# A change to a kernel

A Trainium2 kernel in raw Bass. Each change is traced through the code before it is run; then its result is given, and at the end why.

## The inputs

From the reference program:

~~~python
D_MODEL = 1024
BATCH = 1
SEQ = 256
DEPTH = 2
PLE_DIM = 256
N_NORMS = 6
EPS = 1e-6
D_RNN = 1024
N_RNN_BLOCKS = 16
RNN_BLOCK = D_RNN // N_RNN_BLOCKS
CONV_WIDTH = 4
LRU_C = 8.0
N_DIFF_HEADS = 8
DIFF_HEAD_DIM = 64
DIFF_V_DIM = 2 * DIFF_HEAD_DIM
D_QK = N_DIFF_HEADS * 2 * DIFF_HEAD_DIM
D_ATTN = N_DIFF_HEADS * DIFF_V_DIM
ROPE_THETA = 10000.0
Q_BLOCK = 128
D_FF = 3584
N_EXPERTS = 8
TOP_K = 2
N_DENSE_LAYERS = (DEPTH + 1) // 2
N_MOE_LAYERS = DEPTH // 2
D_IN = 2 * D_RNN + 2 * D_QK + D_ATTN + 2 * D_MODEL
SPLIT_POINTS = (D_RNN, 2 * D_RNN, 2 * D_RNN + D_QK, 2 * D_RNN + 2 * D_QK,
                2 * D_RNN + 2 * D_QK + D_ATTN, 2 * D_RNN + 2 * D_QK + D_ATTN + D_MODEL)
kernel_name = 'hybrid_rglru_diffattn_moe_block'
~~~

The reference program's inputs, by name, type and shape:

~~~text
x: float32 [1, 256, 1024]
p: float32 [2, 1, 256, 256]
positions: int32 [1, 256]
norm_g: float32 [2, 6, 1024]
w_in: float32 [2, 1024, 7168]
conv_w: float32 [2, 4, 1024]
conv_b: float32 [2, 1024]
lru_wa: float32 [2, 16, 64, 64]
lru_ba: float32 [2, 1024]
lru_wx: float32 [2, 16, 64, 64]
lru_bx: float32 [2, 1024]
lru_lam: float32 [2, 1024]
diff_lambda: float32 [2, 4, 64]
subln_g: float32 [2, 128]
w_proj_a: float32 [2, 1024, 1024]
w_proj_b: float32 [2, 1024, 1024]
w_out: float32 [2, 1024, 1024]
ffn_w_gate: float32 [1, 1024, 3584]
ffn_w_up: float32 [1, 1024, 3584]
ffn_w_down: float32 [1, 3584, 1024]
router_w: float32 [1, 1024, 8]
moe_w_gate: float32 [1, 8, 1024, 3584]
moe_w_up: float32 [1, 8, 1024, 3584]
moe_w_down: float32 [1, 8, 3584, 1024]
ple_w_proj: float32 [2, 256, 1024]
ple_w_gate: float32 [2, 1024, 1024]
~~~

## The kernel

This version passes the check below. Parts that the changes do not touch are left out, as marked.

~~~python
import math
from contextlib import ExitStack
import numpy as np
import concourse.bass as bass
from concourse import mybir
ALU = mybir.AluOpType
ACT = mybir.ActivationFunctionType
AX = mybir.AxisListType
F32 = mybir.dt.float32
F32R = mybir.dt.float32r
I32 = mybir.dt.int32
P = 128
D = 1024
SEQ = 256
DEPTH = 2
KT = D // P
# ... lines 17 to 23 left out
D_FF = 3584
FT = D_FF // P
# ... lines 26 to 30 left out
CH = 2048
RAW = 6
HC = CH // 2
SPL = 3
# ... lines 35 to 38 left out
FFN0 = PP0 + 1
GATE0 = FFN0 + FFN
# ... lines 41 to 55 left out
assert FFN % RAW == 0 and FFN % SPL == 0
def bass_hybrid_rglru_diffattn_moe(nc, x, p, positions, norm_g, w_in, conv_w, conv_b, lru_wa, lru_ba, lru_wx,
# ... lines 58 to 61 left out
    with ctx:
        base0 = 16512
        cursor = [base0]
        def at(name, off, shape, dt=F32):
            return nc.alloc_sbuf_tensor_at(name, shape, dt, offset=off)
# ... lines 67 to 72 left out
        first = cursor[0]
        whi = [keep(f"whi{i}", [P, CH], F32R) for i in range(SPL)]
        wlo = [keep(f"wlo{i}", [P, CH], F32R) for i in range(SPL)]
        X = keep("X", [P, BLK, D])
# ... lines 77 to 80 left out
        BEFORE = keep("BEFORE", [P, P])
        IOTA = keep("IOTA", [P, P])
        MASK = keep("MASK", [P, SEQ])
        COS = keep("COS", [P, SEQ])
        SIN = keep("SIN", [P, SEQ])
        V1 = keep("V1", [P, 98])
        V2 = keep("V2", [P, P])
        SPLAM = keep("SPLAM", [P, DEPTH * KT])
        GSUB = keep("GSUB", [P, DEPTH])
        NLAM = keep("NLAM", [P, DEPTH])
        EPSC = keep("EPSC", [P, 1])
        RW = keep("RW", [P, KT, EXPERTS])
        SQJ = keep("SQJ", [P, 512])
        RINV = keep("RINV", [P, SEQ])
        STAT = keep("STAT", [P, 24])
        JUNK = keep("JUNK", [P, 1])
        SM = keep("SM", [P, 144])
        RT = keep("RT", [P, 14, BLK, EXPERTS])
        AMX = keep("AMX", [P, 2, 4])
        ASUM = keep("ASUM", [P, 2, 4])
        AR = keep("AR", [P, 2, 4])
        JR = keep("JR", [P, BLK, MAX_JOBS + 1])
        JINFO = keep("JINFO", [P, 5], I32)
        def beside(off, phase):
            return off + (first + phase - off) % LANE
        arena = beside(cursor[0], MOVING)
        KB = 1024
        end = 229344
# ... lines 109 to 114 stand in the diff
        o_bd = o_rin + 8 * KB + LANE
        BD = at("BD", o_bd, [P, 2, KT, P])
        YAH = at("YAH", o_rin, [P, KT, SEQ], F32R)
        YAL = at("YAL", o_bd, [P, KT, SEQ], F32R)
        o_rt = o_bd + 8 * KB
        T2 = at("T2", o_rt, [P, KT, SEQ])
        IG = at("IG", o_rt + 8 * KB, [P, KT, SEQ])
        SC = at("SC", o_bd, [P, 2, 3 * SEQ])
        WT = at("WT", o_rt, [P, 2, 3 * P])
        OSQ = at("OSQ", o_rt + 8 * KB, [P, 2, SEQ])
        o_gel = o_rt + 16 * KB
        GEL = at("GEL", o_gel, [P, KT, SEQ])
        SGB = at("SGB", o_gel, [P, BLK, D])
        U = at("U", o_gel, [P, KT, SEQ])
        SQ = at("SQ", o_gel, [P, KT, SEQ])
        o_q = o_gel + 8 * KB
        Q = at("Q", o_q, [P, KT, SEQ])
        K = at("K", o_q + 8 * KB, [P, KT, SEQ])
        V = at("V", o_q + 16 * KB, [P, BLK, D])
        o_sga = o_q + 24 * KB
        SGA = at("SGA", o_sga, [P, BLK, D])
        QT = at("QT", o_sga, [P, 3, 2, SEQ])
        QW = at("QW", o_rin, [P, 4, 2, SEQ])
        COSR = at("COSR", o_sga + 6 * KB, [P, SEQ])
        SINR = at("SINR", o_sga + 7 * KB, [P, SEQ])
        top = o_sga + 8 * KB
# ... lines 141 to 144 left out
        YBH, YBL = HH, HL
        FH = at("FH", a1, [P, FT, SEQ], F32R)
        FL = at("FL", a1 + 28 * KB, [P, FT, SEQ], F32R)
        FS = at("FS", a1 + 56 * KB, [P, 2, 512])
        FA = at("FA", a1 + 60 * KB, [P, 2, 512])
# ... lines 150 to 152 left out
        GROW = (at("GROW0", o_q, [P, D]), at("GROW1", a1 + 56 * KB, [P, D]), at("GROW2", o_q + 8 * KB, [P, D]),
                at("GROW3", o_q, [P, D]), at("GROW4", a0 + 12 * KB, [P, D]), at("GROW5", o_q + 8 * KB, [P, D]))
        ZG = (at("ZG0", o_q + 4 * KB, [P, D]), at("ZG1", a1 + 60 * KB, [P, D]), at("ZG2", o_q + 12 * KB, [P, D]),
              at("ZG3", o_q + 4 * KB, [P, D]), at("ZG4", a0 + 52 * KB, [P, D]), at("ZG5", o_q + 12 * KB, [P, D]))
        ZGB = {2: at("ZGB2", o_q + 16 * KB, [P, D]), 5: at("ZGB5", o_sga, [P, D])}
        SQR = (at("SQR0", o_q + 20 * KB, [P, 256]), at("SQR1", o_sga + 4 * KB, [P, 256]))
        Z = (at("Z0", o_q, [P, BLK, D]), at("Z1", a0 + 16 * KB, [P, BLK, D]))
# ... lines 160 to 166 left out
        ATH = at("ATH", a1 + 8 * KB, [P, FT, TOKENS], F32R)
        ATL = at("ATL", a1 + 22 * KB, [P, FT, TOKENS], F32R)
        o_m = a0 + 52 * KB
        FACC = at("FACC", o_q, [P, BLK, D])
        FTWO = at("FTWO", a0, [P, BLK, D])
        XROW = at("XROW", a0 + 8 * KB, [P, D])
# ... lines 173 to 191 left out
        PLACE = at("PLACE", o_l + 512, [P, 5, BLK, EXPERTS])
# ... lines 193 to 213 left out
        B = [ctx.enter_context(nc.psum_tensor(f"bank{i}", [P, 512], F32)) for i in range(8)]
        def sem(name):
            return ctx.enter_context(nc.semaphore(name))
# ... lines 217 to 219 left out
        s_pe = sem("s_pe")
# ... lines 221 to 269 left out
        s_hr = sem("s_hr")
        s_os = sem("s_os")
        s_yf = sem("s_yf")
        s_ybh = sem("s_ybh")
        s_yb = sem("s_yb")
        s_m = sem("s_m")
        s_hrc = sem("s_hrc")
        s_b0 = sem("s_b0")
        s_pv = sem("s_pv")
        s_mt = sem("s_mt")
        s_mh = sem("s_mh")
        s_ml = sem("s_ml")
        s_z = sem("s_z")
        s_zq = sem("s_zq")
        s_zd = sem("s_zd")
        s_zh = sem("s_zh")
        s_zb = sem("s_zb")
        s_zs = sem("s_zs")
        s_zp = sem("s_zp")
        s_xn = sem("s_xn")
        s_xq = sem("s_xq")
        s_xb = sem("s_xb")
        s_xs = sem("s_xs")
        s_tp = sem("s_tp")
        s_hf = sem("s_hf")
        s_hh = sem("s_hh")
        s_hl = sem("s_hl")
        f_g = sem("f_g")
        f_u = sem("f_u")
        f_s = sem("f_s")
        f_a = sem("f_a")
        f_h = sem("f_h")
        f_l = sem("f_l")
        s_ph = sem("s_ph")
        s_pl = sem("s_pl")
        s_pp = sem("s_pp")
        s_pz = sem("s_pz")
        s_pg = sem("s_pg")
        r_lg = sem("r_lg")
        r_d = sem("r_d")
        r_e = sem("r_e")
        r_sel = sem("r_sel")
        r_rk = sem("r_rk")
        r_j = sem("r_j")
        r_ht = sem("r_ht")
        r_x = sem("r_x")
        r_t = sem("r_t")
        m_s = sem("m_s")
        m_d = sem("m_d")
        m_t0 = sem("m_t0")
        m_g = sem("m_g")
        m_gh = sem("m_gh")
        m_gl = sem("m_gl")
        m_y = sem("m_y")
        m_yd = sem("m_yd")
        m_no = sem("m_no")
        m_lz = sem("m_lz")
        m_hd = sem("m_hd")
# ... lines 328 to 353 left out
            return 2 * ((c - 12) // 2 if c < 16 else (c - 20) // 2 + 2) + blk
        def first_block(layer, c):
            return 10 * layer + unit(c, 0) // 2 + 1
        def by_scalar(c):
            return 4 <= c < 16
        def rows(w):
            return w.rearrange("(k p) n -> p k n", p=P)
        def straight(bank):
            return bank[:, :].rearrange("p (n a) -> p a n", a=2)
        def by_halves(row):
            return row.rearrange("p (a n) -> p a n", a=2)
        def half(h):
            return slice(512 * h, 512 * h + 512)
        def order(n, b, h):
            return 2 * b + h + 1 if n in (1, 4) else 2 * h + b + 1
        def zcount(n, b, h):
            return 4 * n + order(n, b, h)
        def xcount(n, b, h):
            return 4 * n + 2 * b + h + 1
        def pcount(n, b, h):
            return {2: 0, 4: 5, 5: 9}[n] + order(n, b, h)
        def part(q):
            return slice(512 + 256 * q, 768 + 256 * q)
        def hcount(m, b, h):
            return 4 * (m if m < 4 else m - 1) + (2 * h + b + 1 if m in (0, 3) else 2 * b + h + 1)
        def tcount(m, b, h):
# ... lines 380 to 385 stand in the diff
        T_BANK = (((4, 6), (5, 7)), ((2, 3), (2, 3)), ((2, 3), (2, 3)), ((6, 7), (2, 3)), ((2, 3), (2, 3)),
                  ((6, 7), (2, 3)))
        ROW_BANK = (7, 1)
        TURN_BANK = (3, 7)
        @block.sync
        def _(sp):
            def load(b, jobs, src, k):
                if isinstance(jobs, int) and b + FFN * jobs < RAW:
                    pass
                else:
                    sp.wait_ge(s_lo, 2 * (b - RAW + 1) + 2 * FFN * jobs)
                sp.dma_start(raw[b % RAW][:, :].rearrange("p (k n) -> p k n", k=k), src).then_inc(s_w[b % RAW], 16)
            def mixer(layer):
                b = BASE[layer]
                wi = rows(w_in[layer])
                for c in range(28):
                    if layer == 0 and c == 1:
                        sp.wait_ge(s_ld1, 16 * N_LD1)
                    if layer == 0 and c == 2:
                        sp.dma_start(DL[:, :, :],
                                     diff_lambda.rearrange("l j d -> (l j) d").partition_broadcast(P)).then_inc(s_ld2, 16)
                        sp.dma_start(PT[:, :, :], p.rearrange("l b (k t) d -> t (l b k) d", t=P)).then_inc(s_ld2, 16)
                        sp.dma_start(RW[:, :, :], rows(router_w[0])).then_inc(s_ld2, 16)
                    if by_tokens(c):
                        col, kk = GROUP[c // 4] * D + (c % 4 // 2) * 512, 4 * (c % 2)
                        load(b + c, 0, wi[:, kk:kk + 4, col:col + 512], 4)
# ... lines 412 to 423 left out
            def expert(jobs, e):
                wg, wu, wd = (w[0, bass.ds(e, 1)].rearrange("a (k p) n -> p (a k) n", p=P)
                              for w in (moe_w_gate, moe_w_up, moe_w_down))
                for g in range(3):
                    for n, w in enumerate((wg, wu)):
                        for h in range(4):
                            load(MOE0 + 8 * g + 4 * n + h, jobs, w[:, 2 * h:2 * h + 2, 1024 * g:1024 * g + 1024], 2)
                for n, w in enumerate((wg, wu)):
# ... lines 432 to 435 left out
            for blk in range(BLK):
                sp.dma_start(X[:, blk, :], x[0, P * blk:P * blk + P, :]).then_inc(s_ldx[blk], 16)
# ... lines 438 to 442 left out
            for s in range(2):
                load(FFN0 + 2 * s, 0, gate[:, :, 256 * s:256 * s + 256], 8)
                load(FFN0 + 2 * s + 1, 0, up[:, :, 256 * s:256 * s + 256], 8)
            with sp.Fori(0, 2) as it:
                for s in range(2, 8):
                    for n, w in enumerate((gate, up)):
                        b = FFN0 + 2 * s + n
                        sp.wait_ge(s_lo, 2 * (b - RAW + 1) + 24 * it)
                        sp.dma_start(raw[b % RAW][:, :].rearrange("p (k n) -> p k n", k=8),
                                     w[:, :, bass.ds(it * 1536 + 256 * s, 256)]).then_inc(s_w[b % RAW], 16)
            for d in range(14):
                load(FFN0 + GU + d, 0, rows(ffn_w_down[0])[:, 2 * d:2 * d + 2, :], 2)
# ... lines 455 to 466 left out
            for blk in range(BLK):
                for h in range(2):
                    sp.wait_ge(s_xn, xcount(5, blk, h))
                    sp.dma_start(out[0, P * blk:P * blk + P, half(h)], X[:, blk, half(h)]).then_inc(s_out, 16)
            sp.wait_ge(s_out, 64)
        @block.gpsimd
        def _(pool):
# ... lines 474 to 487 left out
            for n, (row, fill) in enumerate(((96, -1.0), (64, 1.0), (32, -1.0))):
# ... lines 489 to 495 left out
            def gates(layer):
                for kind, w in enumerate((lru_wa, lru_wx)):
# ... lines 498 to 518 left out
            pool.wait_ge(f_l, FT // 2)
            gain_row(GROW[1], 0, 3, s_g)
            pool.wait_ge(s_pe, 2 * (FFN0 + FFN))
            gain_row(GROW[2], 0, 5, s_g)
            pool.wait_ge(s_pe, 2 * (GATE0 + 2))
# ... lines 524 to 571 left out
            for b in range(BLK):
                for c, dst in enumerate((FACC, FTWO)):
# ... lines 574 to 584 left out
        def _(act):
            chain = [0]
            def link(ins):
                chain[0] += 1
                ins.then_inc(s_ac, 1)
                act.wait_ge(s_ac, chain[0])
# ... lines 591 to 603 left out
            def hi(b, jobs=0, parts=range(2)):
                act.wait_ge(s_w[b % RAW], 16 * (b // RAW + 1) + 16 * (FFN // RAW) * jobs)
                for e in parts:
                    if not (isinstance(jobs, int) and b + FFN * jobs < SPL):
                        act.wait_ge(s_pe, 2 * (b - SPL) + e + 1 + 2 * FFN * jobs)
                    r = slice(HC * e, HC * e + HC)
                    nc.scalar.activation(whi[b % SPL][:, r], raw[b % RAW][:, r], ACT.Copy).then_inc(s_hi, 1)
# ... lines 611 to 619 left out
            def square_z(n, b, h):
                if n in (0, 3):
                    if b == 0:
                        act.wait_ge(s_z, (1 if n == 0 else 8) + h)
                    else:
                        act.wait_ge(s_pe, 2 * (BASE[n // 3] + 36 + 2 * h + 2))
                    square(B[Z_BANK[b][h]][:, :], ssz(b, h), s_zq)
                elif n == 1:
                    if (b, h) == (1, 1):
                        act.wait_ge(s_pe, 2 * (FFN0 + FFN))
# ... lines 630 to 645 left out
            def square_x(m, b):
                for h in range(2):
# ... lines 648 to 651 left out
                    square(X[:, b, half(h)], ssx(b, h), s_xq)
# ... lines 653 to 657 left out
            def gained(m, b, h, dst, s):
                layer, n = m // 3, 2 * (m % 3)
                act.wait_ge(s_tp, tcount(m, b, h))
                bank = B[T_BANK[m][b][h]]
                for i in range(4):
                    t = 4 * h + i
                    ins = nc.scalar.activation(dst[:, t, P * b:P * b + P], bank[:, P * i:P * i + P], ACT.Copy,
                                               scale=gcol(layer, n, t))
                ins.then_inc(s, 1)
            def high(m, b, h):
                gained(m, b, h, HH, s_hh)
# ... lines 669 to 684 left out
            for b in range(1, SPL):
# ... lines 686 to 702 left out
            def bank2(n):
                return B[n][:, :].rearrange("p (t s) -> p t s", t=2)
            def gate_functions(layer, j):
                for t in (2 * j, 2 * j + 1):
                    act.wait_ge(s_gt, KT * layer + t + 1)
                    bank = B[3 if t % 2 == 0 else 7]
                    col = layer * KT + t
                    link(nc.scalar.activation(T2[:, t, :], bank[:, 0:SEQ], ACT.Sigmoid, bias=V2[:, 80 + col:81 + col]))
                    nc.scalar.activation(IG[:, t, :], bank[:, SEQ:], ACT.Sigmoid, bias=V2[:, 96 + col:97 + col])
# ... lines 712 to 720 left out
            def evict(layer, c, blk):
                if blk == 0:
                    act.wait_ge(s_b0, first_block(layer, c))
                else:
                    act.wait_ge(s_pe, 2 * (BASE[layer] + c + 1))
# ... lines 726 to 745 left out
            def mixer(layer):
                b = BASE[layer]
                for c in range(MIX - 4):
                    if c in (13, 15, 21, 23, 25, 27):
                        evict(layer, c, 0)
                    if c < 35:
                        hi(b + c + SPL)
# ... lines 753 to 756 left out
                    if 4 <= c < 12:
# ... lines 758 to 761 left out
                        nc.scalar.activation(QT[:, i % 3, :, :], bank2(c % 3), ACT.Copy).then_inc(s_eva, 1)
                    elif c == 20:
                        act.wait_ge(s_evd, evd(layer, 19))
                        nc.scalar.activation(GEL[:, :, :], GEL[:, :, :], ACT.Gelu_apprx_tanh).then_inc(s_ge, 1)
                    elif c == 22:
# ... lines 767 to 814 left out
                    if c == 35:
# ... lines 816 to 818 left out
                        hi(b + c + SPL)
# ... lines 820 to 822 left out
            def embed(layer, b, h):
                if (b, h) == (1, 1):
                    act.wait_ge(s_pe, 2 * ((PP0, PLEP1)[layer] + 1))
                else:
                    act.wait_ge(s_pz, 3 * layer + 2 * b + h + 1)
                nc.scalar.activation(by_halves(PP[layer][:, b, half(h)]), straight(B[PP_BANK[b][h]]),
                                     ACT.Copy).then_inc(s_pp, 1)
            def gate_part(layer, jobs, q):
                if q == 0:
                    act.wait_ge(s_zh, layer + 1)
                else:
                    act.wait_ge(s_pe, 2 * ((MOE0 if layer else GATE0) + 4) + 2 * FFN * jobs)
# ... lines 835 to 837 left out
            def gate(layer, jobs, b, h):
# ... lines 839 to 841 left out
                else:
                    act.wait_ge(s_pe, 2 * ((MOE0 if layer else GATE0) + 2 * h + 2) + 2 * FFN * jobs)
# ... lines 844 to 854 left out
            hi(FFN0)
# ... lines 856 to 863 left out
            hi(FFN0 + 1)
# ... lines 865 to 870 left out
            hi(FFN0 + 2)
            def dense(s, b, it):
                for n in range(2):
                    nb = b + n + SPL
                    act.wait_ge(s_w[nb % RAW], 16 * (nb // RAW + 1) + 32 * it)
                    for e in range(2):
                        act.wait_ge(s_pe, 2 * (b + n) + e + 1 + 24 * it)
                        r = slice(HC * e, HC * e + HC)
                        nc.scalar.activation(whi[nb % SPL][:, r], raw[nb % RAW][:, r], ACT.Copy).then_inc(s_hi, 1)
                q = (b - FFN0) // 2 % 2
                act.wait_ge(f_g, s + 3)
                nc.scalar.activation(FS[:, q, :], FS[:, q, :], ACT.Silu).then_inc(f_s, 1)
                act.wait_ge(f_a, s + 3)
                nc.scalar.activation(FH[:, bass.ds(2 * s, 2), :] if not isinstance(s, int) else pair(FH, s),
                                     FA[:, q, :].rearrange("p (t s) -> p t s", t=2), ACT.Copy).then_inc(f_h, 1)
            for s in range(2):
                dense(s, FFN0 + 2 * s, 0)
            with act.Fori(0, 2) as it:
                nc.scalar.activation(JUNK[:, :], EPSC[:, :], ACT.Silu)
                for q in range(2, 8):
                    dense(6 * it + q, FFN0 + 2 * q, it)
            for d in range(12):
                if d == 8:
                    table(ACT.Sqrt)
                hi(FFN0 + GU + d + SPL)
# ... lines 896 to 977 left out
            def job(j, last):
                nc.scalar.activation(JUNK[:, :], EPSC[:, :], ACT.Silu)
                for c in range(FFN):
                    if c == FFN - 1:
                        act.wait_ge(s_pe, 2 * (MOE0 + FFN) + 2 * FFN * j)
# ... lines 983 to 987 left out
                    if not last or c < FFN - 1:
                        hi(MOE0 + c + SPL, j)
# ... lines 990 to 1041 left out
        def _(dve):
# ... lines 1043 to 1047 left out
            def link(ins):
                dve.wait_ge(s_dc, mark(ins))
# ... lines 1050 to 1052 left out
            def bank2(n):
                return B[n][:, :].rearrange("p (t s) -> p t s", t=2)
# ... lines 1055 to 1057 left out
            def lo_half(b, e, jobs=0):
                dve.wait_ge(s_hi, 2 * b + e + 1 + 2 * FFN * jobs)
                r = slice(HC * e, HC * e + HC)
                v.tensor_tensor(wlo[b % SPL][:, r], raw[b % RAW][:, r], whi[b % SPL][:, r].bitcast(F32),
                                ALU.subtract).then_inc(s_lo, 1)
            for s, n in ((f_g, 2), (f_a, 2), (m_a, 2), (m_tl, 1)):
# ... lines 1064 to 1067 left out
            def rest(m, b, h):
                layer, n = m // 3, 2 * (m % 3)
                dve.wait_ge(s_hh, hcount(m, b, h))
                bank = B[T_BANK[m][b][h]]
                for i in range(4):
                    t = 4 * h + i
                    ins = v.scalar_tensor_tensor(out=HL[:, t, P * b:P * b + P], in0=bank[:, P * i:P * i + P],
                                                 scalar=gcol(layer, n, t), in1=HH[:, t, P * b:P * b + P].bitcast(F32),
# ... lines 1076 to 1092 left out
            def inverse_row(i, bank):
                dve.wait_ge(s_rt, i)
                link(v.tensor_copy(RINV[:, :], B[bank][:, 0:SEQ]))
# ... lines 1096 to 1112 left out
            def add_half(n, b, h):
                src = ZGB[n] if b == 1 and n in ZGB else ZG[n]
                dve.wait_ge(s_dc, last_g[b][h])
                v.scalar_tensor_tensor(out=X[:, b, half(h)], in0=src[:, half(h)], scalar=stat(RZ, b),
                                       in1=X[:, b, half(h)], op0=ALU.mult, op1=ALU.add).then_inc(s_xn, 1)
# ... lines 1118 to 1121 left out
            def scaled(dst, src):
                return v.tensor_tensor(dst, src, RINV[:, :].unsqueeze(1).to_broadcast([P, 2, SEQ]), ALU.mult)
            def convolve(layer, j):
                link(scaled(RIN[:, 2 * j:2 * j + 2, 3:], bank2(j % 3)))
# ... lines 1126 to 1201 left out
            def normalise_heads(layer, g):
                dve.wait_ge(s_hr, 2 * layer + g + 1)
                for i in (4 * g, 4 * g + 2):
                    o = OALL[:, i:i + 2, :]
                    ins = v.scalar_tensor_tensor(out=o, in0=o, scalar=GSUB[:, layer:layer + 1], in1=bank2(4 + i // 2),
# ... lines 1207 to 1232 left out
            def gated(layer, c, blk):
# ... lines 1234 to 1237 left out
                else:
                    dve.wait_ge(s_pe, 2 * (BASE[layer] + c + 1))
# ... lines 1240 to 1246 left out
            def merged_low(layer, h, blk):
                dve.wait_ge(s_mh, 4 * layer + 2 * h + blk + 1)
                r = (slice(None), slice(4 * h, 4 * h + 4), slice(P * blk, P * blk + P))
# ... lines 1250 to 1253 left out
            def mixer(layer):
                b = BASE[layer]
                for c in range(MIX - 4):
# ... lines 1257 to 1260 left out
                    if c < 35:
                        lo(b + c + SPL)
                    if c == 0:
                        inverse_row(2 * layer + 1, 3)
# ... lines 1265 to 1276 left out
                    if 16 <= c < 20:
                        if c == 16:
                            dve.wait_ge(s_bl, KT * (layer + 1))
                        scaled(pair(GEL, c - 16), bank2(c % 3)).then_inc(s_evd, 1)
# ... lines 1281 to 1311 left out
                    if c == 35:
# ... lines 1313 to 1316 left out
                        lo(b + c + SPL)
# ... lines 1318 to 1322 left out
            def embedded(layer, b, h):
                i = 5 * layer + order(2, b, h)
                dve.wait_ge(s_pp, 4 * layer + 4)
# ... lines 1326 to 1367 left out
            for b in range(1, SPL):
# ... lines 1369 to 1377 left out
            v.tensor_reduce(SM[:, 68:72], TT[:, 3, :].rearrange("p (a d) -> p a d", a=4), AX.X,
# ... lines 1379 to 1383 left out
            lo(MIX - 1)
            bias_z(0, 1)
            lo(PP0)
            gain_z(0, 0, 1)
            add_z(0, 0)
            gain_z(0, 1, 0)
            lo(FFN0)
            rest(1, 0, 0)
            gain_z(0, 1, 1)
            add_z(0, 1)
            rest(1, 0, 1)
            rest(1, 1, 0)
            rest(1, 1, 1)
            lo(FFN0 + 1)
            for b in range(BLK):
                bias_x(1, b)
            for b in range(BLK):
                inverse_x(1, b)
            lo(FFN0 + 2)
            def dense(s, b, it):
                q = (b - FFN0) // 2 % 2
                fs, fa = (t[:, q, :].rearrange("p (t s) -> p t s", t=2) for t in (FS, FA))
                for n in range(2):
                    nb = b + n + SPL
                    for e in range(2):
                        dve.wait_ge(s_hi, 2 * nb + e + 1 + 24 * it)
# ... lines 1410 to 1421 stand in the diff
                v.tensor_tensor(fa, fs, fa, ALU.mult).then_inc(f_a, 1)
                dve.wait_ge(f_h, s + 1)
                to = bass.ds(2 * s, 2) if not isinstance(s, int) else slice(2 * s, 2 * s + 2)
                v.tensor_tensor(FL[:, to, :], fa, FH[:, to, :].bitcast(F32), ALU.subtract).then_inc(f_l, 1)
            for s in range(2):
                dense(s, FFN0 + 2 * s, 0)
            with dve.Fori(0, 2) as it:
                for q in range(2, 8):
                    dense(6 * it + q, FFN0 + 2 * q, it)
            for d in range(12):
                lo(FFN0 + GU + d + SPL)
            gain_z(1, 0, 0)
            bias_z(1, 0)
            gain_z(1, 0, 1)
            add_z(1, 0)
            gain_z(1, 1, 0)
            bias_z(1, 1)
            rest(2, 0, 0)
            lo_half(GATE0 + 1, 0)
            gain_z(1, 1, 1)
            add_z(1, 1)
            lo_half(GATE0 + 1, 1)
            rest(2, 0, 1)
            lo(GATE0 + 2)
            rest(2, 1, 0)
            rest(2, 1, 1)
# ... lines 1448 to 1487 left out
            def tokens(b):
                for h in range(2):
                    v.scalar_tensor_tensor(out=HTOK[:, b, half(h)], in0=X[:, b, half(h)], scalar=stat(RC, b),
# ... lines 1491 to 1521 left out
            link(v.tensor_reduce(rt(RANK), CMP[:, 0, :, :, :], AX.X, ALU.add))
# ... lines 1523 to 1527 left out
            link(v.tensor_reduce(SM[:, 50:52], rt(W2), AX.X, ALU.add))
# ... lines 1529 to 1552 left out
            v.tensor_reduce(SM[:, 141:141 + MAX_EXTRA], index, AX.X, ALU.add)
            link(v.tensor_reduce(JR[:, :, EXPERTS:EXPERTS + MAX_EXTRA], slots, AX.X, ALU.add))
# ... lines 1555 to 1565 left out
            def places():
                both = [P, BLK, EXPERTS]
                over_row, row, first, second = (PLACE[:, n] for n in range(4))
# ... lines 1569 to 1584 left out
                v.tensor_tensor(first, row, rt(O1), ALU.mult)
                link(v.tensor_tensor(second, row, rt(O2), ALU.mult))
                v.tensor_reduce(ROWF[:, 0, :, 0:1], first, AX.X, ALU.add)
                v.tensor_scalar(SM[:, 136:137], SM[:, 140:141], float(TOKENS), -float(TOKENS), ALU.mult, ALU.add)
                link(v.tensor_reduce(ROWF[:, 0, :, 1:2], second, AX.X, ALU.add))
# ... lines 1590 to 1600 left out
            with dve.Fori(0, jobs) as j:
                for c in range(FFN):
                    lo(MOE0 + c + SPL - 1, j)
# ... lines 1604 to 1607 left out
                    if c in PAIRED:
# ... lines 1609 to 1611 left out
                        dve.wait_ge(s_pe, 2 * (MOE0 + up + 1) + 2 * FFN * j)
# ... lines 1613 to 1673 left out
        def _(pe):
            mm = nc.tensor.matmul
            def turns(row):
                return row.rearrange("p (a n) -> p n a", a=2)
            def three_turned(dst, w, x, sl_w, sl_x, start, stop):
                wh, wl = w[0][sl_w], w[1][sl_w]
                xh, xl = x[0][sl_x], x[1][sl_x]
                for n, (a, b) in enumerate(((xh, wh), (xh, wl), (xl, wh))):
                    ins = mm(dst, a, turns(b), start=start and n == 0, stop=stop and n == 2, skip_group_check=True)
                return ins
            def three(dst, w, x, sl_w, sl_x, weights_stay, start, stop):
                wh, wl = w[0][sl_w], w[1][sl_w]
                xh, xl = x[0][sl_x], x[1][sl_x]
                if not weights_stay and dst.shape[-1] == 512:
                    return three_turned(dst, w, x, sl_w, sl_x, start, stop)
                terms = ((wh, xh), (wh, xl), (wl, xh)) if weights_stay else ((xh, wh), (xh, wl), (xl, wh))
                for n, (a, b) in enumerate(terms):
                    ins = mm(dst, a, b, start=start and n == 0, stop=stop and n == 2, skip_group_check=True)
                return ins
            A = slice(None)
            def wslot(b):
                return whi[b % SPL], wlo[b % SPL]
            def split(b, e, jobs=0, turns=0):
                pe.wait_ge(s_lo, 2 * b + e + 1 + 2 * FFN * jobs + 24 * turns)
            def chunk8(b, x, bank, ready=None, jobs=0, turns=0):
                for k in range(KT):
                    if k % 4 == 0:
                        split(b, k // 4, jobs, turns)
                    if ready:
                        ready(k)
                    for t in range(2):
# ... lines 1705 to 1710 stand in the diff
                out = [B[bank][:, SEQ * t:SEQ * t + SEQ] for t in range(2)]
                for k in range(KT):
                    if k % 4 == 0:
                        split(b, k // 4, jobs)
                    if k % 4 == 0:
                        pe.wait_ge(s_hh, hcount(m, 1, k // 4))
                    for t in range(2):
                        cols = slice(256 * k + P * t, 256 * k + P * t + P)
                        mm(out[t], whi[b % SPL][:, cols], HH[:, k, :], start=k == 0 and t == 0, stop=False,
                           skip_group_check=True)
                        mm(out[t], wlo[b % SPL][:, cols], HH[:, k, :], start=False, stop=False, skip_group_check=True)
                for k in range(KT):
                    if k % 4 == 0:
                        pe.wait_ge(s_hl, hcount(m, 1, k // 4))
                    for t in range(2):
                        cols = slice(256 * k + P * t, 256 * k + P * t + P)
                        ins = mm(out[t], whi[b % SPL][:, cols], HL[:, k, :], start=False, stop=k == KT - 1,
                                 skip_group_check=True)
                    if k % 4 == 3:
                        ins.then_inc(s_pe, 1)
            def tokens8(b, x, blk, k0, bank, release, ready=None, jobs=0, middle=None):
                for k in range(4):
                    if k % 2 == 0:
                        split(b, k // 2, jobs)
                    if ready:
                        ready(k0 + k)
                    ins = three(B[bank][:, :], wslot(b), x, (A, half(k)), (A, k0 + k, slice(P * blk, P * blk + P)),
                                False, k0 + k == 0, k0 + k == KT - 1)
                    if release and k % 2 == 1:
                        ins.then_inc(s_pe, 1)
# ... lines 1741 to 1743 left out
            def tokens8_first(b, m, blk, h, bank, release, jobs, middle=None):
                x = slice(P * blk, P * blk + P)
                pe.wait_ge(s_hh, hcount(m, blk, h))
                for k in range(4):
                    if k % 2 == 0:
                        split(b, k // 2, jobs)
                    mm(B[bank][:, :], HH[:, 4 * h + k, x], turns(whi[b % SPL][:, half(k)]), start=k + h == 0,
                       stop=False, skip_group_check=True)
                    mm(B[bank][:, :], HH[:, 4 * h + k, x], turns(wlo[b % SPL][:, half(k)]), start=False, stop=False,
                       skip_group_check=True)
# ... lines 1754 to 1756 left out
                for k in range(4):
                    ins = mm(B[bank][:, :], HL[:, 4 * h + k, x], turns(whi[b % SPL][:, half(k)]), start=False,
                             stop=h == 1 and k == 3, skip_group_check=True)
                    if release and k % 2 == 1:
                        ins.then_inc(s_pe, 1)
                return ins
            def turn_x(m, b, h, free=None):
# ... lines 1764 to 1771 left out
                for i in range(4):
                    t = 4 * h + i
                    ins = nc.tensor.transpose(B[T_BANK[m][b][h]][:, P * i:P * i + P], X[:, b, P * t:P * t + P],
                                              IDENT[:, :])
                ins.then_inc(s_tp, 1)
            def idle_work(bank, n):
                for _ in range(n):
                    mm(B[bank][:, 0:SEQ], ONES[:, :], COS[:, :], start=True, stop=True)
            def inverse_row(m, bank):
                pe.wait_ge(s_rc, 2 * m + 2)
                for b in range(BLK):
                    ins = nc.tensor.transpose(B[bank][:, P * b:P * b + P], stat(RC, b).to_broadcast([P, P]),
                                              IDENT[:, :])
                ins.then_inc(s_rt, 1)
# ... lines 1786 to 1792 left out
            for _ in range(30):
                mm(B[0][:, 0:P], ONES[:, :], ONES[:, :], start=True, stop=True)
# ... lines 1795 to 1802 left out
            def gate_products(layer, t):
# ... lines 1804 to 1810 left out
                bank = B[3 if t % 2 == 0 else 7]
                for kind in range(2):
                    ins = mm(bank[:, SEQ * kind:SEQ * kind + SEQ], BD[:, kind, t, :], U[:, t, :],
                             start=True, stop=True)
                ins.then_inc(s_gt, 1)
            def scores(layer, h):
# ... lines 1817 to 1821 left out
                for m in range(2):
                    r = slice(HD * m, HD * m + HD)
                    mm(B[4 + m][:, 0:P], Q[r, h, 0:P], K[r, h, 0:P], start=True, stop=True)
                for m in range(2):
                    r = slice(HD * m, HD * m + HD)
                    ins = mm(B[4 + m][:, P:P + SEQ], Q[r, h, P:SEQ], K[r, h, :], start=True, stop=True)
                ins.then_inc(s_sc, 1)
            def turn(layer, h):
# ... lines 1830 to 1834 left out
                for i, c in enumerate((0, SEQ, SEQ + P)):
                    ins = nc.tensor.transpose(B[6][:, P * i:P * i + P], sc[:, c:c + P], IDENT[:, :])
                ins.then_inc(s_wt, 1)
            def values(layer, h):
# ... lines 1839 to 1844 left out
                c = slice(P * h, P * h + P)
                mm(B[7][:, 0:SEQ], V[:, 0, c], WT[:, h % 2, 0:SEQ], start=True, stop=False, skip_group_check=True)
                mm(B[7][:, P:SEQ], V[:, 1, c], WT[:, h % 2, SEQ:SEQ + P], start=False, stop=True,
                   skip_group_check=True).then_inc(s_o, 1)
            def head_square(layer, h):
                n = HEADS * layer + h
                pe.wait_ge(s_oc, n + 1)
                for b in range(BLK):
                    ins = mm(B[3][:, 2 * h + b:2 * h + b + 1], OSQ[:, h % 2, P * b:P * b + P], ONES[:, 0:1],
                             start=True, stop=True, skip_group_check=True)
# ... lines 1855 to 1861 left out
            def token_chunk(layer, c):
                x = (HH, HL) if c < 28 else (YAH, YAL) if c < 32 else (YBH, YBL)
                if c == 28:
                    pe.wait_ge(s_ya, layer + 1)
                elif c in (32, 33):
                    pe.wait_ge(s_yb, 2 * layer + c - 31)
                for blk in range(BLK):
                    i = unit(c, blk)
                    if c % 2 == 0:
                        if i < 3:
                            pe.wait_ge(s_eva, eva(layer, 9 + i))
                        elif i == 3:
                            pe.wait_ge(s_eva, eva(layer, 12))
                        elif i < 7:
                            pe.wait_ge(s_evd, evd(layer, 13 + i))
                        elif i < 15:
# ... lines 1878 to 1890 left out
            def mixer(layer):
                b = BASE[layer]
                for c in range(MIX - 4):
                    bank = c % 3
                    if not by_tokens(c) and c >= 3:
                        if c >= 16 and c < 19:
                            pe.wait_ge(s_eva, eva(layer, c - 3))
                        elif by_scalar(c - 3):
# ... lines 1899 to 1903 left out
                    elif c < 28:
                        if c == 1:
                            chunk8(b + c, (HH, HL), bank, lambda k: inverse_row(3 * layer, 3) if k == 4 else None)
                        elif c:
                            chunk8(b + c, (HH, HL), bank)
                        else:
                            chunk8_first(b, 3 * layer, bank)
# ... lines 1911 to 1915 left out
                    if c == 5:
                        for k in range(2):
                            nc.tensor.transpose(B[4][:, P * k:P * k + P], X[:, 0, P * k:P * k + P], IDENT[:, :])
# ... lines 1919 to 1949 left out
            def logits(b):
                for k in range(KT):
                    if k % 4 == 0:
                        pe.wait_ge(s_hf, 2 * b + k // 4 + 1)
                    ins = mm(B[6][:, EXPERTS * b:EXPERTS * b + EXPERTS], HF[:, k, P * b:P * b + P], RW[:, k, :],
                             start=k == 0 and b == 0, stop=k == KT - 1, skip_group_check=True)
                if b:
                    ins.then_inc(r_lg, 1)
            def embed(layer):
                b = (PP0, PLEP1)[layer]
                pe.wait_ge(s_pl, layer + 1)
                for blk in range(BLK):
                    for h in range(2):
                        last = (blk, h) == (1, 1)
                        for k in range(PKT):
                            split(b, k)
                            ins = three(B[PP_BANK[blk][h]][:, :], wslot(b), (PHI, PLO),
                                        (A, slice(D * k + 512 * h, D * k + 512 * h + 512)),
                                        (A, k, slice(P * blk, P * blk + P)), False, k == 0, k == PKT - 1)
                            if last:
                                ins.then_inc(s_pe, 1)
# ... lines 1971 to 1977 left out
                        if (blk, h, layer) == (1, 0, 0):
                            turn_x(1, 1, 1)
            def embed_gates(b, jobs, layer):
                m = 3 * layer + 2
                tokens8_first(b, m, 0, 0, PP_BANK[0][0], False, jobs)
                tokens8_first(b + 1, m, 0, 1, PP_BANK[0][0], False, jobs, lambda: turn_x(m, 1, 0)).then_inc(s_z, 1)
                turn_x(m, 1, 1)
                tokens8_first(b, m, 1, 0, PP_BANK[1][0], True, jobs)
                tokens8_first(b + 1, m, 1, 1, PP_BANK[1][0], True, jobs)
                tokens8(b + 2, (HH, HL), 0, 0, PP_BANK[0][1], False, None, jobs)
                tokens8(b + 3, (HH, HL), 0, 4, PP_BANK[0][1], False, None, jobs).then_inc(s_z, 1)
                for q in range(2):
                    if q:
                        pe.wait_ge(s_pg, 5 * layer + 1)
                    for k in range(KT):
                        if k % 2 == 0:
                            split(b + 2 + k // 4, k % 4 // 2, jobs)
                        ins = three(B[PP_LAST[q]][:, 0:256], wslot(b + 2 + k // 4), (HH, HL),
                                    (A, slice(512 * (k % 4) + 256 * q, 512 * (k % 4) + 256 * q + 256)),
                                    (A, k, slice(P, 2 * P)), False, k == 0, k == KT - 1)
                        if q and k % 2 == 1:
                            ins.then_inc(s_pe, 1)
                    if q == 0:
                        ins.then_inc(s_zh, 1)
            mixer(0)
# ... lines 2003 to 2020 stand in the diff
                    for t in range(2):
                        nc.tensor.transpose(B[7][:, P * t:P * t + P], X[:, 0, P * t:P * t + P], IDENT[:, :])
            for s in range(2):
                dense(s, FFN0 + 2 * s, 0)
            with pe.Fori(0, 2) as it:
                for q in range(2, 8):
                    dense(6 * it + q, FFN0 + 2 * q, it)
            def down(d, k, blk, h):
                b = FFN0 + GU + d
                split(b, k)
                return three(B[Z_BANK[blk][h]][:, :], wslot(b), (FH, FL),
# ... lines 2032 to 2037 stand in the diff
                    for blk in range(BLK):
                        for h in range(2):
                            ins = down(d, k, blk, h)
                    ins.then_inc(s_pe, 1)
            pe.wait_ge(f_l, 14)
            for blk in range(BLK):
                for h in range(2):
                    for d in (12, 13):
                        for k in range(2):
                            ins = down(d, k, blk, h)
                            if (blk, h) == (1, 1):
                                ins.then_inc(s_pe, 1)
                    if (blk, h) != (1, 1):
                        ins.then_inc(s_z, 1)
                    if (blk, h) == (1, 0):
                        turn_x(2, 0, 0)
                        turn_x(2, 0, 1)
            embed_gates(GATE0, 0, 0)
            idle_work(2, 6)
            turn_x(3, 0, 0)
            turn_x(3, 0, 1)
            idle_work(4, 1)
            turn_x(3, 1, 0)
            turn_x(3, 1, 1)
            idle_work(4, 2)
# ... lines 2063 to 2066 left out
            def ranks():
                pe.wait_ge(r_sel, 1)
                sel = (SELR[:, 0, :], SELR[:, 1, :])
                mm(B[6][:, 0:8], BEFR[:, :], sel[0], start=True, stop=True)
                mm(B[6][:, 8:16], ONER[:, :], sel[0], start=True, stop=False)
                mm(B[6][:, 8:16], BEFR[:, :], sel[1], start=False, stop=True)
                mm(B[6][:, 16:24], ONER[:, :], sel[0], start=True, stop=False)
                mm(B[6][:, 16:24], ONER[:, :], sel[1], start=False, stop=True).then_inc(r_rk, 1)
# ... lines 2075 to 2077 left out
            def first_rows(h, b):
                ins = mm(B[ROW_BANK[h]][:, :], DSEL[:, b, :], HTOK[:, b, half(h)], start=b == 0, stop=b == BLK - 1,
                         skip_group_check=True)
# ... lines 2081 to 2089 left out
            def scatter(i, bank):
                mm(B[bank][:, :], S[:, P * (i // 2):P * (i // 2) + P], Y[:, half(i % 2)], start=True,
# ... lines 2092 to 2096 left out
            pe.wait_ge(s_pp, 8)
# ... lines 2098 to 2103 left out
            with pe.Fori(0, jobs) as j:
                for c in range(FFN):
# ... lines 2106 to 2109 left out
                    if c < WIDE:
# ... lines 2111 to 2113 left out
                        for k in range(2):
                            kt = 2 * (part % 4) + k
                            split(b, k, j)
                            for h in range(2):
                                ins = three_turned(B[2 * h + part // 4][:, :], wslot(b), (XGH, XGL),
                                                   (A, slice(D * k + 512 * h, D * k + 512 * h + 512)),
                                                   (A, kt, A), kt == 0, kt == KT - 1)
                            ins.then_inc(s_pe, 1)
                    elif c < GU:
                        f, part = c // 4, c % 4
                        bank = 2 * (f % 2) + part // 2
                        if part % 2 == 0:
                            pe.wait_ge(m_a if part else m_s, 7 * j + (f + 1 if f else 2))
                        for k in range(4):
                            kt = 4 * (part % 2) + k
                            if k % 2 == 0:
                                split(b, k // 2, j)
                            ins = three_turned(B[bank][:, :], wslot(b), (XGH, XGL), (A, slice(512 * k, 512 * k + 512)),
                                               (A, kt, A), kt == 0, kt == KT - 1)
                            if k % 2 == 1:
                                ins.then_inc(s_pe, 1)
                    else:
# ... lines 2136 to 2140 left out
                        for k in range(2):
                            split(b, k, j)
                            for h in range(2):
                                ins = three_turned(B[4 + h][:, :], wslot(b), (ATH, ATL),
                                                   (A, slice(D * k + 512 * h, D * k + 512 * h + 512)),
                                                   (A, 2 * d + k, A), d == 0 and k == 0, d == 13 and k == 1)
                            ins.then_inc(s_pe, 1)
# ... lines 2148 to 2199 left out
~~~

## The check

Each version is built for the chip and then run in the instruction-level simulator with its race detector on. The run must end, and the outputs must be finite and agree with the reference within bounds. A version can fail by a data race, a semaphore race, a deadlock, NaN or inf, wrong values, a read of memory that it has not written, or a refusal by the build. The simulator fills memory that was never written with NaN and refuses most reads of bytes that still belong to an earlier tile.

## Change 1, to the kernel above

~~~diff
--- before.py
+++ after.py
@@ -109,6 +109,7 @@
         a0 = arena
         HH = at("HH", a0, [P, KT, SEQ], F32R)
         HL = at("HL", a0 + 8 * KB, [P, KT, SEQ], F32R)
+        HHL = at("HHL", a0, [P, 2, KT, SEQ], F32R)
         o_rin = a0 + 16 * KB
         a1 = beside(o_rin, HELD)
         RIN = at("RIN", o_rin, [P, KT, SEQ + 3])
@@ -380,6 +381,8 @@
             return 4 * m + (2 * h + b + 1 if m == 0 else 2 * b + h + 1)
         block = ctx.enter_context(nc.Block())
         Z_BANK = ((4, 5), (6, 7))
+        FIRST_FFN = ((0, 1), (2, 4))
+        RING_FFN = ((0, 1), (6, 7), (2, 3))
         M_BANK = ((6, 7), (3, 5))
         PP_BANK = ((0, 4), (1, 5))
         PP_LAST = (5, 0)
@@ -1410,12 +1413,18 @@
                         r = slice(HC * e, HC * e + HC)
                         v.tensor_tensor(wlo[nb % SPL][:, r], raw[nb % RAW][:, r], whi[nb % SPL][:, r].bitcast(F32),
                                         ALU.subtract).then_inc(s_lo, 1)
+                    if isinstance(s, int):
+                        if (s, n) == (0, 0):
+                            inverse_row(2, 6)
+                        ins = scaled(fa if n else fs, bank2(FIRST_FFN[s][n]))
+                    else:
+                        for t, bank in enumerate(RING_FFN[(b - FFN0 + n) % 3]):
+                            ins = v.tensor_reduce((FA if n else FS)[:, q, SEQ * t:SEQ * t + SEQ],
+                                                  B[bank][:, :].rearrange("p (a n) -> p n a", a=2), AX.X, ALU.add)
+                        link(ins)
+                        ins = scaled(fa if n else fs, fa if n else fs)
                     if n == 0:
-                        if isinstance(s, int) and s == 0:
-                            inverse_row(2, 6)
-                        scaled(fs, bank2(2 * q)).then_inc(f_g, 1)
-                    else:
-                        ins = scaled(fa, bank2(2 * q + 1))
+                        ins.then_inc(f_g, 1)
                 ins.then_inc(f_u, 1)
                 dve.wait_ge(f_u, s + 1)
                 dve.wait_ge(f_s, s + 1)
@@ -1705,6 +1714,18 @@
                         ins = three(B[bank][:, SEQ * t:SEQ * t + SEQ], wslot(b), x,
                                     (A, slice(256 * k + P * t, 256 * k + P * t + P)), (A, k, A), True,
                                     k == 0 and t == 0, k == KT - 1)
+                    if k % 4 == 3:
+                        ins.then_inc(s_pe, 1)
+            def chunk8_joined(b, banks, turns):
+                for k in range(KT):
+                    if k % 4 == 0:
+                        split(b, k // 4, 0, turns)
+                    for t in range(2):
+                        cols = slice(256 * k + P * t, 256 * k + P * t + P)
+                        mm(B[banks[t]][:, :].rearrange("p (a n) -> p a n", a=2), whi[b % SPL][:, cols],
+                           HHL[:, :, k, :], start=k == 0, stop=False, skip_group_check=True)
+                        ins = mm(B[banks[t]][:, 0:SEQ], wlo[b % SPL][:, cols], HH[:, k, :], start=False,
+                                 stop=k == KT - 1, skip_group_check=True)
                     if k % 4 == 3:
                         ins.then_inc(s_pe, 1)
             def chunk8_first(b, m, bank, jobs=0):
@@ -2003,18 +2024,19 @@
             merge_out(0)
             embed(0)
             def dense(s, b, it):
-                q = (b - FFN0) // 2 % 2
                 for n in range(2):
-                    pe.wait_ge(f_a if n else f_g, s + 1)
-                    first = isinstance(s, int) and s == 0 and n == 0
-                    if first:
-                        pe.wait_ge(s_pp, 1)
-                        chunk8_first(b, 1, 0)
-                    elif isinstance(s, int) and s == 0:
-                        pe.wait_ge(s_pp, 2)
-                        chunk8(b + n, (HH, HL), 1, scales)
+                    if isinstance(s, int):
+                        pe.wait_ge(s_pp, 2 * s + n + 1 if s == 0 else 3)
+                        if (s, n) == (0, 0):
+                            chunk8_first(b, 1, 0)
+                        else:
+                            chunk8(b + n, (HH, HL), FIRST_FFN[s][n], scales if s == 0 else None)
                     else:
-                        chunk8(b + n, (HH, HL), 2 * q + n, None, 0, it)
+                        if n:
+                            pe.wait_ge(f_g, s + 2)
+                        else:
+                            pe.wait_ge(f_u, s - 1)
+                        chunk8_joined(b + n, RING_FFN[(b - FFN0 + n) % 3], it)
             def scales(k):
                 if k == 4:
                     inverse_row(1, 6)
@@ -2032,6 +2054,7 @@
                              (A, slice(D * k + 512 * h, D * k + 512 * h + 512)),
                              (A, 2 * d + k, slice(P * blk, P * blk + P)), False, d == 0 and k == 0, d == 13 and k == 1)
             pe.wait_ge(s_pp, 4)
+            pe.wait_ge(f_u, FT // 2 - 1)
             for d in range(12):
                 pe.wait_ge(f_l, d + 1)
                 for k in range(2):
~~~

### Trace

1. The hunks, in order.
 - `HHL` `[P, 2, KT, SEQ]` F32R at `a0`, over `HH` and `HL`.
 - Tables `FIRST_FFN = ((0,1),(2,4))` and `RING_FFN = ((0,1),(6,7),(2,3))`.
 - DVE `dense`: int `s` scales one bank of `FIRST_FFN`. The loop form does two `tensor_reduce` from two banks into `FS`/`FA` slot q, then `link(ins)`, then an in-place `scaled`. `f_g` is on the n=0 result.
 - New PE `chunk8_joined` with a full-bank output per t.
 - PE `dense`: new waits on `s_pp`, `f_g` and `f_u`; the `f_a` wait is gone.
 - `pe.wait_ge(f_u, FT // 2 - 1)` before `down`.

2. `HHL`. `HH` takes 8*256*4 = 8192 bytes at `a0`, and `HL` starts at `a0 + 8 * KB`. `HHL[:, 0]` therefore covers exactly `HH`, and `HHL[:, 1]` exactly `HL`. Both hold data before the first joined chunk: `chunk8_first(b, 1, 0)` waits for `s_hh` and for `s_hl` at `hcount(1, 1, k // 4)` and precedes it on PE. No space is added.

3. `chunk8_joined` arithmetic. The moving operand is `[P, 2, 256]`, and the output is a bank viewed as `[P, 2, 256]`, 512 fp32 or one 2 KiB bank, which the Trainium skill's PSUM page allows. At k=0 the first matmul has start set and writes all 512 columns, so no column is left unset. The `wlo` matmul adds onto columns 0 to 255 with start False. Columns 0-255 hold wh·xh + wl·xh, and 256-511 hold wh·xl. Does the missing stop on the upper half matter? The PSUM page says `last_mm` has no observable effect, and `values` already leaves columns 0 to 127 of bank 7 without a stop under `skip_group_check`. Closed.

4. The reduction. `"p (a n) -> p n a"` with AX.X gives 256 sums of two, matching the 256-wide output. It has one PSUM input and a float32 SBUF output, legal on the Vector engine. The value is right.

5. Are the banks complete when DVE reads them? For nb = b+n+3, DVE waits for `s_hi` at 2nb+2 (+24it). ACT makes those increments after `s_pe >= 2 * (b + n) + e + 1 + 24 * it`, e up to 1. Chunk b+n is then complete. Closed.

6. Bank reuse in the ring. Let i = 2s+n.
 - s=2: i=4 → (6,7), wait `f_u >= 1`. That covers `inverse_row(2, 6)` in DVE s=0 and the earlier `gain_z` reads.
 - s=2, n=1: i=5 → (2,3), wait `f_g >= 4`. With the initial 2 (from the list `(f_g, 2)` and ACT's `s + 3`) this is DVE s=1, n=0, the reader of bank 2. Bank 3 was last used by the m=1 turns, closed by `s_hl`.
 - s=3: (0,1) on `f_u >= 2`; (6,7) on `f_g >= 5`, the read of i=4.
 - In general i-3 is n=1 of s-2 for n=0, closed by `f_u >= s-1`. For n=1 it is n=0 of s-1, closed by `f_g >= s+2`.
 - Between trips of the loop, 12 chunks is a multiple of 3: s=7 ends with i=15 → (0,1), and s=8 starts at b=FFN0+4 → (6,7), in sequence.
 The ring closes.

7. First FFN banks. s=0 waits for `s_pp` 1 and 2 for banks 0 and 1 as before; s=1 waits for 3, which has to release bank 4. The ACT order of the `embed` calls is in lines left out. The old wait of 2 for bank 1 fits the order bank 0, bank 1, bank 4, under which 3 is right. Nothing printed contradicts it.

8. `down` uses banks 4 to 7. The last user of (6,7) is i=25, s=12, n=1; `f_u >= 13` covers it. Bank 5 is covered by `s_pp >= 4`, bank 4 by DVE s=1. Banks 2 and 3 are turned into only after `f_l >= 14`. Closed.

9. Deadlock? PE chunk 2s needs `lo` of block 2s, produced by DVE in s-2, n=1, which needs chunk 2s-3. `f_u >= s-1` needs the same chunk plus earlier ACT work. `f_g >= s+2` needs DVE s-1, n=0, which needs chunk 2s-2. All precede the waiting chunk. No cycle.

10. FS/FA slots. Slot q was last touched at s-2. DVE waited there for `f_s` s-1 and `f_h` s-1, so ACT has finished with it. ACT's Silu waits for `f_g`, now on the final scaled result, not on the reduction. Closed.

11. The new pair of neighbours on DVE: does `scaled(fs, fs)` wait for the reductions that write `fs`? The lines are `link(ins)` and then `ins = scaled(...)`, with `link` being `dve.wait_ge(s_dc, mark(ins))`. The body of `mark` is left out, but it returns a value at trace time with no loop index passed, and ACT's printed twin is `chain[0] += 1`, `then_inc(s_ac, 1)`, `wait_ge(s_ac, chain[0])`. Such a target is a Python constant.

12. Run it by hand. `with dve.Fori(0, 2) as it` is traced once; `isinstance(s, int)` being false inside shows a runtime index. The body has q = 2..7 and n = 0, 1, so 12 links. Let the count at entry be C.
 - it=0, q=2, n=0: the increment takes `s_dc` to C+1, the wait is C+1: real. q=4, n=0: fifth link, C+5, real. q=7, n=1: C+12, real.
 - it=1, q=2, n=0 (s=8): `s_dc` is already C+12 while the wait is still C+1. It passes before the reductions finish. q=7, n=1 waits for C+12, also already met.
 All 12 links of the second trip hold nothing.

13. Does another wait order it? Between the second `tensor_reduce` and `scaled` there is only this `link`. The `s_hi` waits stand before the reductions, and `f_g`/`f_u` are incremented after the scaling. By contrast `dve.wait_ge(f_u, s + 1)` carries the runtime `s`, so it stays exact on both trips.

14. Does queue order save it? The Trainium skill's VectorE page says the DRAIN does not make a same-engine read-after-write safe, and measured stale tails of a tile just written by the preceding op. Here `scaled` reads the 256 columns of t=1 written by the instruction directly before. This is an unordered read after write in SBUF.

15. After the loop the hardware count is C+24 while the trace count is C+12, so later links such as those around `gain_z(1, ...)` and `dve.wait_ge(s_dc, last_g[b][h])` pass up to 12 increments early. More unordered pairs follow, but later than s=8. Nothing there blocks, since the count is too high, not too low.

16. Weighing. Banks, values, layout and progress close. The fault met first is the reduce-to-scale pair on `FS` slot 0 at s=8, on every schedule, because the wait is stale by construction. The only reserve is the unseen body of `mark`. The forecast is a data race on DVE in the second trip of the dense loop.

Verdict before the run: it fails with a data race (chance of passing: 7 in 100).

### Result

The version read memory that it had not written, or went out of bounds.

~~~text
RuntimeError: Attempt to read data for sbuf tensor HHL_91 (id: 48) accessed memory that's potentially conflicting with
  - HH_89 (line 66, 
~~~

## Trying a fix

The message, cut after `(line 66, `, refuses a read through `HHL_91`, id 48, of bytes that belong to `HH_89`. Line 66 is the allocation in `at`. The change's line `HHL = at("HHL", a0, ...)` makes a third tensor over `HH` and `HL`, but nothing writes through it: `gained` writes `HH`, `rest` writes `HL`. `chunk8_joined` then reads `HHL[:, :, k, :]`. Step 2 matched only the addresses. A repair must give writers and reader one tensor, so `HH` and `HL` become views of `HHL`; splitting the joined matmul would undo the change. Steps 11 to 15 name a further fault: the `link` inside `Fori` likely waits for a trace-time count. It is mended too, with a semaphore counted by the runtime `s`.

~~~diff
--- before.py
+++ after.py
@@ -108,7 +108,6 @@
         end = 229344
         a0 = arena
-        HH = at("HH", a0, [P, KT, SEQ], F32R)
-        HL = at("HL", a0 + 8 * KB, [P, KT, SEQ], F32R)
         HHL = at("HHL", a0, [P, 2, KT, SEQ], F32R)
+        HH, HL = HHL[:, 0, :, :], HHL[:, 1, :, :]
         o_rin = a0 + 16 * KB
         a1 = beside(o_rin, HELD)
@@ -302,4 +301,5 @@
         f_h = sem("f_h")
         f_l = sem("f_l")
+        f_red = sem("f_red")
         s_ph = sem("s_ph")
         s_pl = sem("s_pl")
@@ -1422,5 +1422,6 @@
                             ins = v.tensor_reduce((FA if n else FS)[:, q, SEQ * t:SEQ * t + SEQ],
                                                   B[bank][:, :].rearrange("p (a n) -> p n a", a=2), AX.X, ALU.add)
-                        link(ins)
+                        ins.then_inc(f_red, 1)
+                        dve.wait_ge(f_red, 2 * s + n - 3)
                         ins = scaled(fa if n else fs, fa if n else fs)
                     if n == 0:
~~~

All accesses to the pair now name `HHL`, so the joined read meets its own bytes. For `s` from 2 to 13 the new waits count 1 to 24, exact on both trips, and `s_dc` keeps its trace count after the loop. No space is added, one semaphore is. The risks are a left-out line that needs `HH` as a tensor rather than a view, partial overlays such as `GROW4`, and a bank hazard behind the first fault. Passing is more likely than not. Chance of passing: 73 in 100.

The patched version passed the check.

With views of `HHL` the read is no longer refused, and the joined matmul is kept; the patched version was not run on a chip. The views change no address, value or wait, so that hunk only satisfies the check. The `f_red` hunk replaces a wait; no run tested it alone, and the fault it is meant to mend is inferred, since the body of `mark` is left out. "Step 2 matched only the addresses" is false: that step also checked the waits on `s_hh` and `s_hl`.

## Why change 1 failed

The deciding rule comes from the check as stated: the simulator refuses most reads of bytes that still belong to an earlier tile. Before the change, `HH` and `HL` were written and read under their own names.

For this failure only the checker objects. The bytes coincide, and `chunk8_first` on the same PE stream has already waited for both halves of the split. No version was run on a chip.

The trace in hindsight. Step 2 stopped short. It found, rightly, that `HHL[:, 0]` covers `HH` and `HHL[:, 1]` covers `HL` and that "Both hold data". It asked whether the bytes were filled, not under which name. Step 16 drew the false conclusion with "layout and progress close".

Steps 11 to 16 named a second fault: `link` inside `dve.Fori`, its target likely fixed at trace time and so stale on the second trip. That reasoning is plausible but was not shown by a run, since `mark` is not printed, the failing run stopped at the refused read, and the patched version changed both places. Even if right, it first bites at s=8, after the refused read at s=2, so ranking it as met first was false. The patched version waits there on a count taken from the runtime `s`.

The counts of banks and progress in steps 6, 8 and 9 hold.

To carry over. When a change adds an allocation over live tensors to read them in one access pattern, ask of the bytes of each read through the new name which allocation they still belong to. If any of them still belong to an older one, the simulator refuses most such reads, even when addresses, layout and waits are right.
